# A change to a kernel

A Trainium2 kernel in raw Bass. Each change is traced through the code before it is run; then its result is given, and at the end why.

## The inputs

From the reference program:

~~~python
D_MODEL = 1024
BATCH = 1
SEQ = 256
DEPTH = 1
CHUNK = 64
D_POOL = D_MODEL // 2
POOL_WINDOWS = (2, 4, 8, 16)
POOL_GROUPS = len(POOL_WINDOWS)
POOL_GROUP_DIM = D_POOL // POOL_GROUPS
D_CONV = D_MODEL // 2
CONV_WIDTH = 3
D_IN = D_POOL + 3 * D_CONV + 2 * D_MODEL
N_KEYS = 128
N_EXPERTS = N_KEYS * N_KEYS
PEER_HEADS = 8
PEER_QUERY_DIM = 256
PEER_HALF = PEER_QUERY_DIM // 2
PEER_TOPK = 16
PEER_TOKEN_BLOCK = 128
RMS_EPS = 1e-6
HEAD_DIM = 64
MIX_WIDTH = D_MODEL
RWKV_WIDTH = MIX_WIDTH // 2
MOBA_WIDTH = MIX_WIDTH - RWKV_WIDTH
RWKV_HEADS = RWKV_WIDTH // HEAD_DIM
MOBA_HEADS = MOBA_WIDTH // HEAD_DIM
DECAY_LORA = max(32, int(round(1.8 * D_MODEL ** 0.5 / 32)) * 32)
AAA_LORA = max(32, int(round(1.8 * D_MODEL ** 0.5 / 32)) * 32)
GATE_LORA = max(32, int(round(0.6 * D_MODEL ** 0.8 / 32)) * 32)
RWKV_LN_EPS = 64e-5
RWKV_PROJ = 3 * RWKV_WIDTH + DECAY_LORA + AAA_LORA + GATE_LORA
MOBA_PROJ = 3 * MOBA_WIDTH
IN_COLS = RWKV_PROJ + MOBA_PROJ
TOP_K = 4
def setup_inputs(seed=0):
    out = dict(first_inputs(seed))
    for name, value in second_inputs(seed + 1).items():
        if name != "x":
            out[name + "_2"] = value
    return out
def setup_inputs(seed=0):
    import zlib
    import numpy as np
    out = dict(_drawn_inputs(seed))
    spreads = {}
    factors = {'pool_scale': 2.718,
     'norm1_g_2': 3.817,
     'rwkv_w_up_2': 8.0,
     'rwkv_k_k_2': 36.216,
     'rwkv_k_a_2': 3.604,
     'rwkv_ln_g_2': 38.848,
     'rwkv_ln_b_2': 64.0,
     'q_norm_g_2': 6.982,
     'k_norm_g_2': 7.706,
     'b_router_2': 45.304,
     'b_gate_up_2': 64.0,
     'b_down_2': 190.288,
     'norm2_g_2': 8.0}
    for name, (base, spread) in spreads.items():
        noise = np.random.default_rng([zlib.crc32(name.encode()), seed]).standard_normal(out[name].shape)
        drawn = base * np.exp(spread * noise) if base else spread * noise
        out[name] = __import__('jax').numpy.asarray(drawn.astype(out[name].dtype))
    for name, factor in factors.items():
        out[name] = (out[name] * factor).astype(out[name].dtype)
    return out
~~~

## The kernel

This version passes the check below. Parts that the changes do not touch are left out, as marked.

~~~python
from contextlib import ExitStack
import numpy as np
import concourse.bass as bass
from concourse import mybir
F32 = mybir.dt.float32
U32 = mybir.dt.uint32
I32 = mybir.dt.int32
ALU = mybir.AluOpType
ACT = mybir.ActivationFunctionType
AX_X = mybir.AxisListType.X
P = 128
D = 1024
T = 256
TT = T // P
# ... lines 15 to 24 left out
HK = HEADS * TOPK
# ... lines 26 to 32 left out
HD = 64
# ... lines 34 to 68 left out
def stream_order():
# ... lines 70 to 76 left out
    for tt in range(TT):
# ... lines 78 to 80 left out
        seq += [("o2", i, tt) for i in range(N_O2)]
    return seq
STREAM = stream_order()
AT = {c: n for n, c in enumerate(STREAM)}
LAID = list(dict.fromkeys(c[:2] for c in STREAM))
ROW = {c: n for n, c in enumerate(LAID)}
C_BR, C_O1, C_Q, C_KEYS = (AT[k, 0] for k in ("br", "o1", "q", "keys"))
# ... lines 88 to 99 left out
PICKS = TT * HK
# ... lines 101 to 103 left out
LAST_PICK = {b: max(c for c in range(PICKS) if c % GB == b) for b in range(GB)}
# ... lines 105 to 112 left out
PIECES_BY = [min(2 * c + 2, PIECES) + max(0, c + 1 - SELECT_AT) for c in range(PICKS)]
# ... lines 114 to 144 left out
assert max(SLOT.values()) < PICKS
# ... lines 146 to 172 left out
def ada_runs(i):
    runs = [[0, 1]]
    for g in range(1, 4):
        if slot_of(AT["ada", 4 * i + g]) == slot_of(AT["ada", 4 * i + g - 1]) + 1:
# ... lines 177 to 188 left out
M_GROUP, M_LORA, M_GUP, M_ROUTER = 0, 512, 1024, 2048
N_MATS = M_ROUTER + KD * NE
def build(nc, xd, stream, colsd, matsd, rowsd, badad, expert_uv, w_gate_up, w_down, bias_moe, out):
    with ExitStack() as ctx:
# ... lines 193 to 200 left out
        mats = gates_mats[:, 2 * D:2 * D + N_MATS]
# ... lines 202 to 210 left out
        ident2 = sb("ident2", [P, HD])
        late = sb("late", [P, 2 * P])
        before = late[:, 0:P]
# ... lines 214 to 222 left out
        arena = sb("arena", [P, AR])
        psum = ctx.enter_context(nc.psum_tensor("psum", [P, 8, 512], F32))
        def area(at, *dims, parts=P):
            n = int(np.prod(dims))
            assert at + n <= AR, (at, dims)
            v = arena[0:parts, at:at + n]
            if len(dims) == 2:
                v = v.rearrange("p (a b) -> p a b", a=dims[0])
            if len(dims) == 3:
                v = v.rearrange("p (a b c) -> p a b c", a=dims[0], b=dims[1])
            return v
# ... lines 234 to 241 left out
        u_pad = area(11264, POOL_G, PADW)
        q_a = area(12352, POOL_G, PADW)
        q_b = area(13440, POOL_G, PADW)
        cnt = area(14528, POOL_G, T)
        few = cnt[:, :, 0:16]
        pT = area(15552, POOL_G, T)
        aT = area(16576, POOL_G, T)
        cv = area(17600, 4, 2 + T)
        cT = area(18632, 4, T)
        mT = area(11264, KD, T)
        gffn = area(14528, D)
        h2 = [area(0, D), area(17536, D)]
        gfin = area(18560, D)
        h2T = area(2048, KD, T)
        qT = [area(15552, 2 * PAIR, T), area(8192, 2 * PAIR, T)]
        S = area(4096, TT, HP, NK)
        cand = area(1024, PAIR, TOPK * TOPK)
        eq = area(1536, PAIR * TOPK, TOPK)
        sm = 13312
        top_s = area(sm, PAIR, 2, TOPK)
        top_i = area(sm + 64, PAIR, 2, TOPK).bitcast(U32)
        top_f = area(sm + 128, PAIR, 2, TOPK)
        fin_s = area(sm + 192, PAIR, TOPK)
        fin_p = area(sm + 224, PAIR, TOPK).bitcast(U32)
        pos_u = area(sm + 256, 2, PAIR * TOPK).bitcast(U32)
        pos_f = area(14336, 2, PAIR * TOPK)
        sel_f = area(14400, 2, PAIR * TOPK)
        diag = area(19584, 4, 64)
        peer_i = area(19904, TT, HK).bitcast(U32)
        peer_h = late[:].rearrange("p (a k) -> p a k", a=TT)
        ada_sum = area(0, 2, 4, CW)
        brow = gates_mats[:, 512:2048].rearrange("p (i c) -> p i c", i=N_PARTS)
        rows_of = [area(20160 + CHUNK * i, 2, D) for i in range(OWN)]
        rows_of += [ring[:, i, :].rearrange("p (u d) -> p u d", u=2) for i in G_SLOTS]
        stat_c = sb("stat_c", [P, KD])
        gsm = sb("gsm", [P, 4, HEADS])
        peer_g = sb("peer_g", [P, TT, HK])
        full_st = area(19656, 2, P)
        full_ts = peer_g[:, 0, :]
        def tiles(at0, at1, *dims):
            return [area(at0, *dims), area(at1, *dims)]
        xn3 = tiles(0, 17536, D)
        hT3 = tiles(3584, 18560, KD, P)
        mk = area(1024, 4, T)
        mv = area(2048, TT, W2)
        dist = area(17280, T)
        ymT = tiles(3072, 16384, 4, P)
        mq = tiles(6656, 19584, 4, P)
        msq = tiles(7168, 17536, 2, 4 * P)
        mrs = tiles(8192, 11264, 2, 4 * P)
        sc = [area(7168, NH, P), area(17536, NH, T)]
        prT = [[area(8192 + 512 * i, 4, 1, P) for i in range(2)], tiles(1024, 17536, 4, TT, P)]
        PT1 = P + 1
        pt = tiles(4608, 4096, 15, PT1)
        ps = tiles(9216, 6032, 15, P)
        r_, k_, v_ = ([s[:, 4 * i:4 * i + 4, :] for s in ps] for i in range(3))
        wd = tiles(11136, 7952, 4, P)
        aa = tiles(11648, 8464, 4, P)
        kk = tiles(12160, 8976, 4, P)
        t1 = tiles(12672, 9488, 4, P)
        t2 = tiles(13184, 10000, 4, P)
        pc = tiles(13696, 10512, 4, P)
        gg = tiles(14208, 13312, 4, P)
        bon = tiles(14720, 13824, 4, P)
        bt = tiles(15232, 14336, 4, P)
        kt_ = tiles(15744, 14848, 4, P)
        ar = tiles(16256, 15360, 4, 2, P)
        restart = tiles(0, 11024, P)
        tok = tiles(3584, 3072, 4, W2)
        wu = tiles(5632, 5120, NH, P)
        gr = tiles(6656, 6144, 2, NH, 2 * CL)
        nts = tiles(7680, 7168, NH, CL)
        si = tiles(7936, 7424, NH, 2, CL)
        pw_t = tiles(8448, 7936, NH, CL)
        az = tiles(8704, 8192, NH, 2, HD)
        phi = tiles(11776, 11264, P // CL, 4, HD)
        qt = tiles(9728, 9216, 4, P)
        yT = tiles(15232, 14336, 4, P)
        dn = tiles(5632, 7168, 4, P)
        dsq = tiles(6144, 7680, 4, P)
# ... lines 322 to 329 stand in the diff
        gmoe = area(9216, 512)
        xs = area(6144, W2)
        xT = area(6656, 4, P)
        ag = area(7168, 512)
        au = area(7680, 512)
        sg = area(8192, 512)
        act_t = area(8704, 4, P)
        ye = sg
        sct = area(9728, TT, P)
        oh = area(9984, TT, CAP)
        ohw = area(10112, TT, 2 * CAP)
        sel_e = area(10368, CAP)
        bmoe = area(10496, D)
        m0 = 11520
        lg = peer_g[:, 0, 64:64 + TT * NE].rearrange("p (a e) -> p a e", a=TT)
        eqe = area(m0 + 64, TT, NE)
        wts = area(m0 + 192, TT, NE)
        rank = area(m0 + 256, TT, NE + 1)
        wsum = area(m0 + 392, 2, TT)
        most = area(10432, 1)
        most_i = area(10433, 1).bitcast(I32)
        mx = gsm[:, 0:2, :]
        top8 = peer_g[:, 0, 48:48 + 8 * TT].rearrange("p (a b) -> p a b", a=TT)
        pl = peer_g[:, 0, 0:4 * NC].rearrange("p (a b) -> p a b", a=4)
        shifted_col = peer_g[:, 0, 4 * NC:4 * NC + 15].unsqueeze(2)
        loaded_c = sem("loaded_c")
        loaded_x = [sem(f"loaded_x{i}") for i in range(TT)]
        loaded_p = sem("loaded_p")
        loaded_rows = sem("loaded_rows")
        consts = sem("consts")
        const_step = sem("const_step")
        landed = [sem(f"landed{i}") for i in range(SLOTS)]
        chunk_done = sem("chunk_done")
        vec_step = sem("vec_step")
        ms_ready = sem("ms_ready")
        std_ready = sem("std_ready")
        xn_ready = [sem(f"xn_ready{i}") for i in range(4)]
        turned = [sem(f"turned{i}") for i in range(4)]
        hT_ready = [sem(f"hT_ready{i}") for i in range(4)]
        cb_sig = sem("cb_sig")
        ada_summed = sem("ada_summed")
        ada_row = sem("ada_row")
        mod_mm = sem("mod_mm")
        mod_out = sem("mod_out")
        ev_ready = sem("ev_ready")
        z_out = sem("z_out")
        p_ready = sem("p_ready")
        group_mm = sem("group_mm")
        a_ready = sem("a_ready")
        c_ready = sem("c_ready")
        br_mm = sem("br_mm")
        m_ready = sem("m_ready")
        x_mid = sem("x_mid")
        part_mm = sem("part_mm")
        q_mm = sem("q_mm")
        q_out = sem("q_out")
        s_mm = sem("s_mm")
        s_out = sem("s_out")
        exp_in = sem("exp_in")
        exp_out = sem("exp_out")
        gate_made = sem("gate_made")
        idx_ready = sem("idx_ready")
        row_in = [sem(f"row_in{i}") for i in range(GB)]
        dot_done = sem("dot_done")
        weight_step = sem("weight_step")
        diag_ready = sem("diag_ready")
        v_done = sem("v_done")
        stored = sem("stored")
        mb_out = sem("mb_out")
        rw_out = sem("rw_out")
        msq_ready = sem("msq_ready")
        msum_mm = sem("msum_mm")
        m_norm = sem("m_norm")
        mqk_ready = sem("mqk_ready")
        sc_mm = sem("sc_mm")
        sc_read = sem("sc_read")
        mexp_in = sem("mexp_in")
        mexp_out = sem("mexp_out")
        prob_ready = sem("prob_ready")
        pr_mm = sem("pr_mm")
        prT_ready = sem("prT_ready")
        pv_mm = sem("pv_mm")
        ym_ready = sem("ym_ready")
        ps_ready = sem("ps_ready")
        lora_in = sem("lora_in")
        lora_mm = sem("lora_mm")
        sig_out = sem("sig_out")
        dec_out = sem("dec_out")
        ksq_ready = sem("ksq_ready")
        ksum_mm = sem("ksum_mm")
        kn_in = sem("kn_in")
        log_ready = sem("log_ready")
        knorm_out = sem("knorm_out")
        rkk_ready = sem("rkk_ready")
        bon_mm = sem("bon_mm")
        tilde = sem("tilde")
        tok_mm = sem("tok_mm")
        tok_ready = sem("tok_ready")
        gram_mm = sem("gram_mm")
        gram_out = sem("gram_out")
        nt_mm = sem("nt_mm")
        nt_out = sem("nt_out")
        ps_mm = sem("ps_mm")
        ps_out = sem("ps_out")
        pt_mm = sem("pt_mm")
        pt_out = sem("pt_out")
        ix_out = sem("ix_out")
        wu_mm = sem("wu_mm")
        wu_out = sem("wu_out")
        q2_out = sem("q2_out")
        yp_mm = sem("yp_mm")
        fg_mm = sem("fg_mm")
        fg_out = sem("fg_out")
        st_mm = sem("st_mm")
        st_out = sem("st_out")
        ys_mm = sem("ys_mm")
        ys_out = sem("ys_out")
        ln_mm = sem("ln_mm")
        ln_sq = sem("ln_sq")
        ln_norm = sem("ln_norm")
        y_done = sem("y_done")
        router_mm = sem("router_mm")
        gmoe_moved = sem("gmoe_moved")
        wr_out = sem("wr_out")
        hT_more = sem("hT_more")
        picks_ready = sem("picks_ready")
        count_ready = sem("count_ready")
        loaded_b = sem("loaded_b")
        oh_ready = sem("oh_ready")
        ohw_ready = sem("ohw_ready")
        sel_ready = sem("sel_ready")
        g_mm = sem("g_mm")
        xs_ready = sem("xs_ready")
        xt_mm = sem("xt_mm")
        xT_ready = sem("xT_ready")
        gu_mm = sem("gu_mm")
        xt_scaled = sem("xt_scaled")
        up_ready = sem("up_ready")
        rk_made = sem("rk_made")
        gate_ready = sem("gate_ready")
        gu_read = sem("gu_read")
        sg_ready = sem("sg_ready")
        act_ready = sem("act_ready")
        at_mm = sem("at_mm")
        actT_ready = sem("actT_ready")
        y_mm = sem("y_mm")
        ye_ready = sem("ye_ready")
        sct_mm = sem("sct_mm")
        sct_ready = sem("sct_ready")
        sum_mm = sem("sum_mm")
        acc_done = sem("acc_done")
        out_ready = sem("out_ready")
        def uses(n):
            return 16 * sum(slot_of(m) == slot_of(n) for m in range(n + 1))
        def slot(n):
            return ring[:, slot_of(n), :]
        def wide(n):
            return slot(n).rearrange("p (k c) -> p k c", k=KD)
# ... lines 488 to 494 stand in the diff
        def place(at):
            if at in in_arena:
                return area(in_arena[at], 2, CHUNK)
            if at == GATES_MATS:
                return gates_mats[:, 0:2 * CHUNK].rearrange("p (a c) -> p a c", a=2)
            lo, hi = in_ring[at]
            return ring[:, lo:hi + 1:hi - lo, :]
        def pair_in(at):
            others = sorted(in_arena) + [GATES_MATS]
            if at in others:
                n_sem = list(in_ring.values())[others.index(at)][1]
            else:
                n_sem = in_ring[at][0]
            return landed[n_sem], 16 * sum(slot_of(n) == n_sem for n in range(C_MOE))
        def last_pass_place(q):
            return ((NE - 1) * E_PAIRS + q) % PLACES
        def further_passes(eng, work):
            eng.wait_ge(count_ready, 1)
            count = eng.value_load(most_i[0:1, 0:1], min_val=0, max_val=T)
            with eng.If(count > CAP):
                with eng.Fori(1, PASSES) as p:
                    with eng.If(count > p * CAP):
                        work(p)
        block = ctx.enter_context(nc.Block())
        @block.sync
        def _(sp):
            for tt in range(TT):
                sp.dma_start(xres[:, tt, :], xd[tt * P:(tt + 1) * P, :]).then_inc(loaded_x[tt], 16)
            sp.dma_start(cols[:], colsd).then_inc(loaded_c, 16)
            held = {}
            for n in LOADS:
                if C_MB + N_GATHER <= n < C_MB + N_GATHER + GR:
                    sp.wait_ge(v_done, LAST_PICK[RING_ORDER[n - C_MB - N_GATHER]] + 1)
                elif slot_of(n) in held:
                    sp.wait_ge(chunk_done, held[slot_of(n)] + 1)
                if n == C_MB + N_FIRST:
                    sp.wait_ge(v_done, PICKS - LEFT)
                held[slot_of(n)] = n
                kind = STREAM[n][:2]
                width = KD * LAST if kind == ("rw", N_RW - 1) else CHUNK
                sp.dma_start(slot(n)[:, 0:width], stream[ROW[kind], :, 0:width]).then_inc(landed[slot_of(n)], 16)
            def pair(e, q, at):
                if q < GU_PAIRS:
                    src = w_gate_up[e, q * 2 * P:(q + 1) * 2 * P, :].rearrange("(p i) c -> p i c", i=2)
                else:
                    r = (q - GU_PAIRS) * 4 * P
                    src = w_down[e, r:r + 4 * P, :].rearrange("(p i k) c -> p i (k c)", i=2, k=2)
                sp.dma_start(place(at), src).then_inc(pair_in(at)[0], 16)
            for m in range(PLACES):
# ... lines 544 to 556 stand in the diff
                else:
                    sp.wait_ge(chunk_done, AT["o2", N_O2 - 1, TT - 1] + 1)
                pair(m // E_PAIRS, m % E_PAIRS, m)
            for m in range(PLACES, AHEAD * E_PAIRS):
                sp.wait_ge(chunk_done, C_MOE + (m - PLACES + 1))
                pair(m // E_PAIRS, m % E_PAIRS, m % PLACES)
            with sp.Fori(0, (NE - AHEAD) // ROUND) as i:
                for k in range(ROUND * E_PAIRS):
                    m = AHEAD * E_PAIRS + k
                    sp.wait_ge(chunk_done, i * (ROUND * E_PAIRS) + (C_MOE + m - PLACES + 1))
                    pair(i * ROUND + m // E_PAIRS, m % E_PAIRS, m % PLACES)
            def experts(p):
                with sp.Fori(0, NE) as e:
                    for q in range(E_PAIRS):
                        sp.wait_ge(chunk_done, (p * NE + e) * E_PAIRS + (C_MOE + q - E_PAIRS + 1))
                        pair(e, q, last_pass_place(q))
            further_passes(sp, experts)
            sp.wait_ge(out_ready, 1)
            for tt in range(TT):
                sp.dma_start(out[tt * P:(tt + 1) * P, :], xres[:, tt, :]).then_inc(stored, 16)
            sp.wait_ge(stored, 16 * TT)
        @block.gpsimd
        def _(pool):
            made = [0]
            def make(ins):
                made[0] += 1
                ins.then_inc(const_step, 1)
                pool.wait_ge(const_step, made[0])
            def number(out, pattern, base=0, by_row=0):
                return pool.iota(out, pattern, base=base, channel_multiplier=by_row,
                                 allow_small_or_imprecise_dtypes=True)
            def keep(m, src, pattern, op, base=0, by_row=0):
                return pool.affine_select(out=m, in_=src, compare_op=op, fill=0.0, base=base, pattern=pattern,
                                          channel_multiplier=by_row)
            make(pool.memset(ident[:], 0.0))
            make(pool.memset(ones[:], 1.0))
            make(pool.affine_select(out=ident[:], in_=ident[:], compare_op=ALU.not_equal, fill=1.0, base=0,
                                    pattern=[[-1, P]], channel_multiplier=1))
            make(pool.memset(gates_mats[:, 0:2 * D], 0.0))
            make(number(few, [[0, POOL_G], [1, 16]], base=1))
            for g in range(POOL_G):
                make(pool.memset(cnt[:, g, 16:], 0.5 ** (g + 1)))
            make(number(iota16[:], [[1, TOPK]]))
            make(pool.memset(stat[:, 6:7], EPS))
            make(pool.memset(stat[:, 7:8], LN_EPS))
            make(number(iota_e[:], [[1, NE + 1]]))
            make(number(bias_of[:], [[0, CAP]], by_row=1))
            hb = headblk[:].rearrange("p (b c) -> p b c", b=2)
            make(keep(hb, ones[:].rearrange("p (b c) -> p b c", b=2), [[-HD, 2], [0, HD]], ALU.is_ge, by_row=1))
            make(keep(hb, hb, [[HD, 2], [0, HD]], ALU.is_ge, base=HD - 1, by_row=-1))
            in_chunks = [[-CL, P // CL], [0, CL]]
            for m, op in ((0, ALU.is_gt), (1, ALU.is_ge)):
                mm = full_st[:, m, :]
                make(keep(mm, ones[:], [[1, P]], op, by_row=-1))
                mm = mm.rearrange("p (b c) -> p b c", c=CL)
                make(keep(mm, mm, in_chunks, ALU.is_ge, by_row=1))
            mm = full_ts
            make(keep(mm, ones[:], [[-1, P]], ALU.is_gt, by_row=1))
            mm = mm.rearrange("p (b c) -> p b c", c=CL)
            make(keep(mm, mm, [[CL, P // CL], [0, CL]], ALU.is_ge, base=CL - 1, by_row=-1))
            pool.sem_inc(consts, 1)
            for c in range(PICKS):
                b, tt, k = c % GB, c // HK, c % HK
                if c in IDX_AT:
                    pool.wait_ge(idx_ready, IDX_AT[c])
                if c >= GB:
                    pool.wait_ge(v_done, c - GB + 1)
                elif b >= OWN:
                    pool.wait_ge(chunk_done, max(n for n in range(C_MB) if slot_of(n) == G_SLOTS[b - OWN]) + 1)
                pool.indirect_dma_start(rows_of[b].rearrange("p u d -> p (u d)"), None, expert_uv,
                                        bass.IndirectOffsetOnAxis(peer_i[:, tt, k:k + 1], 0)).then_inc(row_in[b], 16)
                if c == HK:
                    make(number(dist, [[1, T]], base=-P, by_row=-1))
                    pool.affine_select(out=dist, in_=dist, compare_op=ALU.is_ge, fill=NEG, base=P, pattern=[[-1, T]],
                                       channel_multiplier=1).then_inc(consts, 1)
            pool.wait_ge(v_done, PICKS)
            make(number(iota_slot, [[0, 2], [1, CAP]], base=1))
            keep(before, ones[:], [[1, P]], ALU.is_gt, by_row=-1).then_inc(consts, 1)
        @block.scalar
        def _(act):
# ... lines 637 to 664 left out
            act.dma_start(mats, matsd).then_inc(loaded_p, 16)
# ... lines 666 to 681 left out
            for n in range(N_Z):
                act.wait_ge(chunk_done, AT["z", n] + 1)
# ... lines 684 to 686 left out
                elif n < 8:
# ... lines 688 to 725 left out
            def weight(c):
# ... lines 727 to 736 left out
                if c >= 4:
                    act.wait_ge(v_done, c - 3)
                act.activation(diag[:, c % 4, :], ident2[:], ACT.Copy,
                               scale=peer_w[:, 0, c % 4:c % 4 + 1]).then_inc(diag_ready, 1)
            def attention(tt):
# ... lines 742 to 744 left out
                for q, dst in enumerate((mq[tt], mk[:, :, a:b], mv[:, tt, :].rearrange("p (a t) -> p a t", a=4))):
                    yield "mb%d.1" % (2 * q + 1)
                    act.wait_ge(chunk_done, AT["mb", MB_ORDER[2 * q + 1], tt] + 1)
# ... lines 748 to 751 left out
                act.activation(mrs[tt], psum[:, B0:B0 + 2, :], ACT.Ln, scale=1.0 / HD, bias=stat[:, 6:7]).then_inc(m_norm, 1)
# ... lines 753 to 756 left out
                for h in range(NH):
                    act.activation(sc[tt][:, h, :], sc[tt][:, h, :], ACT.Exp, scale=float(HD) ** -0.5,
# ... lines 759 to 768 left out
            def mixer(tt):
# ... lines 770 to 782 left out
                def columns(q):
                    i = RW_ORDER[2 * q]
                    act.wait_ge(chunk_done, AT["rw", RW_ORDER[2 * q + 1], tt] + 1)
# ... lines 786 to 836 left out
                act.activation(drs[tt], psum[:, 2, :].rearrange("p (a t) -> p a t", a=4), ACT.Ln, scale=1.0 / HD,
# ... lines 838 to 859 left out
            for c in range(PICKS):
# ... lines 861 to 877 left out
            act.wait_ge(ys_mm, 2 * TT)
# ... lines 879 to 899 left out
        def _(dve):
# ... lines 901 to 943 left out
            def ada_part(i):
                first = AT["ada", 4 * i]
# ... lines 946 to 948 left out
                if i >= 2:
                    dve.wait_ge(chunk_done, AT["ada", 4 * (i - 2) + 3] + 1)
# ... lines 951 to 966 left out
            def ada_rows(i):
                dve.wait_ge(chunk_done, AT["ada", 4 * i + 3] + 1)
# ... lines 969 to 1021 left out
            def mixed_in(tt):
                for m in range(N_O1 // 2):
                    if tt == 0:
                        dve.wait_ge(part_mm, m + 1)
                    else:
                        dve.wait_ge(chunk_done, C_O1 + 2 * m + 2)
# ... lines 1028 to 1041 left out
            dve.tensor_tensor(ident2[:], ident[:, 0:HD], ident[:, HD:P], ALU.add).then_inc(gate_made, 1)
# ... lines 1043 to 1142 left out
            def attention(tt):
# ... lines 1144 to 1157 left out
                for j in range(tt + 1):
                    yield "mscore%d" % j
                    dve.wait_ge(sc_mm, tt + j + 1)
                    for par in range(2):
                        for i in range(heads):
                            c = heads * j + i
                            slope = float(HD) ** 0.5 * 2.0 ** -(2 * c + par + 1)
# ... lines 1165 to 1170 left out
                dve.tensor_scalar(mx[:, 0, :], mx[:, 0, :], -float(HD) ** -0.5, None, ALU.mult).then_inc(mexp_in, 1)
# ... lines 1172 to 1179 left out
            def mixer(tt):
# ... lines 1181 to 1190 left out
                dve.wait_ge(v_done, (tt + 1) * HK)
# ... lines 1192 to 1230 left out
                else:
                    dve.wait_ge(router_mm, 1)
                    dve.tensor_tensor(brow_r[:], brow_r[:], psum[:, 3, 0:NE], ALU.add).then_inc(wr_out, 1)
                    for n in range(KD):
                        w = mats[:, M_ROUTER + n * NE:M_ROUTER + (n + 1) * NE]
# ... lines 1236 to 1319 left out
                if tt == 0:
                    ordered(dve.memset(states[0], 0.0))
# ... lines 1322 to 1371 left out
                for j, b0 in enumerate(FG_BANK[0::2]):
# ... lines 1373 to 1375 left out
                    dve.tensor_tensor(phi[tt][:, 2 * j:2 * j + 2, :, :], f,
                                      ident2[:].unsqueeze(1).unsqueeze(1).to_broadcast([P, 2, 4, HD]),
                                      ALU.add).then_inc(fg_out, 1)
                def half(t, j):
                    return t[:, :, HD * j:HD * j + HD].rearrange("p c (s t) -> p s c t", s=2)
                def y_half(j, at):
                    return psum[:, Y_BANK[2 * j]:Y_BANK[2 * j] + 2, at:at + P].rearrange("p s (c t) -> p s c t", c=4)
                for c in range(P // CL):
                    yield "st%d" % c
                    g = tt * (P // CL) + c
                    if g < NC - 1:
                        dve.wait_ge(st_mm, g + 1)
                        dve.tensor_tensor(states[g + 1], psum[:, FG_BANK[c], T:2 * T].rearrange("p (a i) -> p a i", a=4),
                                          pl[:, :, g:g + 1].to_broadcast([P, 4, HD]), ALU.mult).then_inc(st_out, 1)
                    if c == 2:
                        yield "yp"
                        dve.wait_ge(yp_mm, tt + 1)
                        for j in range(2):
                            dve.tensor_tensor(half(qt[tt], j), y_half(j, 0), half(ar[tt][:, :, 1, :], j),
                                              ALU.add).then_inc(q2_out, 1)
                yield "ys"
                for j in range(2):
                    dve.wait_ge(ys_mm, 2 * tt + j + 1)
# ... lines 1399 to 1402 left out
                ordered(dve.scalar_tensor_tensor(dn[tt], bank4(0), -1.0 / HD, yT[tt], ALU.mult, ALU.add))
# ... lines 1404 to 1413 left out
                for m in range(N_O2 // 2):
                    yield "or%d" % (2 * m + 1)
                    dve.wait_ge(chunk_done, AT["o2", 2 * m + 1, tt] + 1)
# ... lines 1417 to 1440 left out
            for c in range(PICKS):
# ... lines 1442 to 1526 left out
        def _(pe):
# ... lines 1528 to 1560 left out
            def ada(i):
# ... lines 1562 to 1566 left out
                for g in range(4):
                    pe.matmul(psum[32 * g:32 * g + 32, 6 + i % 2, 0:CW], ones[:, 0:32], ada_sum[:, i % 2, g, :],
                              start=True, stop=True).then_inc(chunk_done, 1)
# ... lines 1570 to 1582 left out
            def groups():
# ... lines 1584 to 1586 left out
                for g in range(POOL_G):
                    last = pe.matmul(psum[:, GROUP_BANK[g], (g % 2) * T:(g % 2) * T + T],
                                     mats[:, M_GROUP + g * P:M_GROUP + (g + 1) * P], pT[:, g, :], start=True, stop=True)
# ... lines 1590 to 1592 left out
            for n in range(N_Z):
                if n >= 4:
                    pe.wait_ge(z_out, n - 3)
                elif n >= 2:
                    pe.wait_ge(hT_ready[0], 4 * n - 4)
                channels(AT["z", n], hT, 2 + n % 4).then_inc(chunk_done, 1)
# ... lines 1599 to 1606 left out
            def branches(tt, ks):
                ts = slice(tt * P, (tt + 1) * P)
                for k in ks:
# ... lines 1610 to 1615 left out
                    elif k == 0:
                        pe.wait_ge(z_out, N_Z)
                    for b, act_in in ((0, aT), (1, cT)):
                        w = slot(C_BR + 2 * pair + b).rearrange("p (k c) -> p k c", k=4)
                        for q in range(4):
                            last = pe.matmul(psum[:, 2 + k % 4, b * P:(b + 1) * P], w[:, q, (k % 4) * P:(k % 4 + 1) * P],
                                             act_in[:, q, ts], start=(q == 0), stop=(q == 3))
                            if tt and k == 4 and b == 0 and q == 0:
                                last.then_inc(chunk_done, 1)
                        if tt and k % 4 == 3 and b == 0:
                            last.then_inc(chunk_done, 1)
                    last.then_inc(br_mm, 1)
            def mixed_out(tt):
                pe.wait_ge(m_ready, KD * (tt + 1))
                for n in range(N_O1):
                    if tt == 0:
                        chunk(C_O1 + n)
                    for k in range(KD):
# ... lines 1634 to 1636 left out
                        if tt and n == 0 and k == 0:
                            last.then_inc(chunk_done, 1)
                    if tt:
                        last.then_inc(chunk_done, 1)
                    elif n % 2:
                        last.then_inc(part_mm, 1)
            def query_block(u, i):
# ... lines 1644 to 1657 left out
                elif i == 1 and tt == TT - 1:
                    last.then_inc(chunk_done, 1)
            def key_scores(u):
# ... lines 1661 to 1665 left out
                for i in range(4):
# ... lines 1667 to 1669 left out
                    if i == 0 and tt == TT - 1:
                        last.then_inc(chunk_done, 1)
                last.then_inc(s_mm, 1)
                if u == len(UNITS) - 1:
                    pe.wait_ge(s_mm, len(UNITS) + 1)
                    pe.sem_inc(chunk_done, 1)
# ... lines 1676 to 1683 left out
            def weighted(c):
# ... lines 1685 to 1693 left out
                last.then_inc(v_done, 1)
# ... lines 1695 to 1706 left out
            def attention(tt):
                nkt = tt + 1
                B0, B1 = MBANK[tt]
                for p, i in enumerate(MB_ORDER):
                    n = AT["mb", i, tt]
# ... lines 1712 to 1731 left out
                    last.then_inc(chunk_done, 1)
# ... lines 1733 to 1739 left out
                for j in range(nkt):
# ... lines 1741 to 1744 left out
                    for i in range(heads):
                        c = heads * j + i
                        for par in range(2):
                            rows = slice(HD * par, HD * par + HD)
# ... lines 1749 to 1764 left out
                for c in range(4):
                    for kt in range(nkt):
                        for par in range(2):
                            h = 2 * c + par
                            last = pe.matmul(psum[HD * par:HD * par + HD, B0, c * P:(c + 1) * P],
                                             mv[:, kt, h * HD:(h + 1) * HD], prT[tt][par][:, c, kt, :],
                                             start=(kt == 0), stop=(kt == nkt - 1), skip_group_check=True)
                last.then_inc(pv_mm, 1)
            def mixer(tt):
# ... lines 1774 to 1777 left out
                if tt == 0:
                    yield "wr"
                    for k in range(KD):
                        last = pe.matmul(psum[:, 3, 0:NE], modcols[:, 2, k:k + 1].to_broadcast([P, P]),
                                         mats[:, M_ROUTER + k * NE:M_ROUTER + (k + 1) * NE],
                                         start=(k == 0), stop=(k == KD - 1))
                    last.then_inc(router_mm, 1)
                for p, i in enumerate(RW_ORDER):
                    n = AT["rw", i, tt]
# ... lines 1787 to 1808 left out
                    last.then_inc(chunk_done, 1)
                    if p == 3:
                        yield "lora"
                        pe.wait_ge(lora_in, 3 * tt + 1)
                        for c in range(4):
                            for i, rows in ((0, slice(0, 64)), (1, slice(64, 128))):
                                last = pe.matmul(psum[:, i, c * P:(c + 1) * P], mats[rows, M_LORA + c * P:M_LORA + (c + 1) * P],
# ... lines 1816 to 1832 left out
                for c in range(4):
                    o = psum[:, 2, c * P:(c + 1) * P]
                    pe.matmul(o, mats[:, M_GUP + c * P:M_GUP + (c + 1) * P], ps[tt][:, 13, :], start=True, stop=False)
                    last = pe.matmul(o, mats[0:LAST, M_GUP + W2 + c * P:M_GUP + W2 + (c + 1) * P], ps[tt][0:LAST, 14, :],
# ... lines 1837 to 1847 left out
                for i, src in enumerate((bt[tt], kt_[tt])):
# ... lines 1849 to 1855 left out
                    for c in range(4):
                        for ch in range(P // CL):
                            ts = chunk_rows(ch)
                            for par in range(2):
                                rows = slice(HD * par, HD * par + HD)
# ... lines 1861 to 1865 left out
                for c in range(4):
                    for ch in range(P // CL):
                        ts = chunk_rows(ch)
                        for par in range(2):
                            rows = slice(HD * par, HD * par + HD)
# ... lines 1871 to 1904 left out
                within(0, gr[tt][:, 1, :, 0:CL], lambda ts, h: v_tok[ts, h, :], HD).then_inc(wu_mm, 1)
# ... lines 1906 to 1914 left out
                for c in range(4):
                    yield "fg%d" % c
                    pe.wait_ge(wu_out, 3 * tt + 3)
                    for i in range(3):
                        for ch in range(P // CL):
                            rows = slice(CL * ch, CL * ch + CL)
                            for par in range(2):
                                h = 2 * c + par
                                hs = slice(h * HD, (h + 1) * HD)
                                x, y = ((wu[tt][rows, h, 0:HD], tok[tt][rows, 1, hs]),
                                        (tok[tt][rows, 1, hs], wu[tt][rows, h, HD:P]),
                                        (tok[tt][rows, 2, hs], tok[tt][rows, 3, hs]))[i]
                                at = (T if i else 0) + c * HD
                                last = pe.matmul(psum[HD * par:HD * par + HD, FG_BANK[ch], at:at + HD], x, y, start=(c == 0 and i == 0),
# ... lines 1929 to 1931 left out
                def by_chunk(off, lhs, rhs, first):
                    for c in range(4):
                        for ch in range(P // CL):
                            ts = chunk_rows(ch)
                            for par in range(2):
                                last = pe.matmul(psum[HD * par:HD * par + HD, Y_BANK[ch], off + c * CL:off + (c + 1) * CL],
# ... lines 1938 to 1940 left out
                for ch in range(P // CL):
                    yield "st%d" % ch
                    g = tt * (P // CL) + ch
                    if g < NC - 1:
# ... lines 1945 to 1947 left out
                        for c in range(4):
                            for par in range(2):
                                rows = slice(HD * par, HD * par + HD)
                                at = T + c * HD
                                last = pe.matmul(psum[rows, FG_BANK[ch], at:at + HD], phi[tt][rows, ch, c, :],
                                                 states[g][rows, c, :], start=False, stop=True, skip_group_check=True)
                        last.then_inc(st_mm, 1)
                    if ch == 2:
                        yield "q2"
                        by_chunk(0, wu[tt][:, :, 0:HD], gr[tt][:, 0, :, CL:], lambda c: c == 0)
                        yield "yp"
                        by_chunk(P, v_tok, gr[tt][:, 1, :, CL:], lambda c: False)
                        by_chunk(P, wu[tt][:, :, HD:P], gr[tt][:, 0, :, CL:], lambda c: False).then_inc(yp_mm, 1)
                yield "ys"
                pe.wait_ge(q2_out, 2 * tt + 2)
                for ch in range(P // CL):
# ... lines 1964 to 1966 left out
                    for c in range(4):
                        for par in range(2):
                            rows = slice(HD * par, HD * par + HD)
                            last = pe.matmul(psum[rows, Y_BANK[ch], P + c * CL:P + (c + 1) * CL],
                                             states[tt * (P // CL) + ch][rows, c, :], qt[tt][rows, c, ts],
                                             start=False, stop=True, skip_group_check=True)
                    if ch % 2:
                        last.then_inc(ys_mm, 1)
# ... lines 1975 to 1984 left out
                for n in range(N_O2):
# ... lines 1986 to 1989 left out
                    for k in range(4):
                        last = pe.matmul(psum[:, OUT_BANK[tt] + n // 2, (n % 2) * CW:(n % 2 + 1) * CW], yT[tt][:, k, :],
                                         wide(AT["o2", n, tt])[:, k, :], start=False, stop=(k == 3), skip_group_check=True)
                    last.then_inc(chunk_done, 1)
# ... lines 1994 to 2010 left out
                for k in range(KD):
# ... lines 2012 to 2015 left out
                    last = pe.matmul(psum[:, 3, 0:NE], hT4[:, k, :], mats[:, M_ROUTER + k * NE:M_ROUTER + (k + 1) * NE],
                                     start=(k == 0), stop=(k == KD - 1))
                last.then_inc(router_mm, 1)
            def output(tt):
                for n in range(N_O2):
                    yield "om%d" % n
                    chunk(AT["o2", n, tt])
# ... lines 2023 to 2026 left out
                    for k in range(4):
                        pe.matmul(psum[:, OUT_BANK[tt] + n // 2, (n % 2) * CW:(n % 2 + 1) * CW], ymT[tt][:, k, :],
                                  wide(AT["o2", n, tt])[:, 4 + k, :], start=(n % 2 == 0 and k == 0), stop=False,
                                  skip_group_check=True)
            first = [started(attention(0)), started(mixer(0)), started(output(0))]
            for c in range(PICKS):
# ... lines 2033 to 2051 left out
            def front_gather(f, frees=False):
                pe.wait_ge(oh_ready, f + 1)
                for tt in range(TT):
                    for h in range(2):
                        last = pe.matmul(psum[CAP * h:CAP * h + CAP, 2, :], oh[:, tt, :], xn4[:, tt, h * 512:(h + 1) * 512],
                                         start=(tt == 0), stop=(tt == TT - 1))
                        if frees and tt == h == 0:
                            last.then_inc(chunk_done, 1)
# ... lines 2060 to 2072 left out
            def expert(it, f, pair):
                pe.wait_ge(xT_ready, f + 1)
                for kt in range(GU_CHUNKS):
# ... lines 2076 to 2084 left out
                    if kt % 2 and kt < GU_CHUNKS - 1:
                        last.then_inc(chunk_done, 1)
# ... lines 2087 to 2102 left out
                for q in range(DN_CHUNKS):
# ... lines 2104 to 2113 left out
                    if q % 2 and q < DN_CHUNKS - 1:
                        last.then_inc(chunk_done, 1)
# ... lines 2116 to 2119 left out
                for tt in range(TT):
                    for h in range(2):
# ... lines 2122 to 2124 left out
                        if tt == 0 and h == 0:
                            last.then_inc(chunk_done, 1)
# ... lines 2127 to 2159 left out
def kernel(**inputs):
# ... lines 2161 to 2181 left out
    parts = {
# ... lines 2183 to 2185 left out
        "mb": chunks(w2[:, :MB]), "rw": np.concatenate([chunks(w2[:, MB:]), last]), "o2": chunks(a["w_out_2"][0])}
# ... lines 2187 to 2202 left out
    mats = np.concatenate([group, lora, gup, router], axis=1)
# ... lines 2204 to 2208 left out
    arrays = {
        "x": a["x"][0], "stream": stream, "cols": cols, "mats": mats, "rows": rows, "bada": bada,
# ... lines 2211 to 2220 left out
~~~

## The check

Each version is built for the chip and then run in the instruction-level simulator with its race detector on. The run must end, and the outputs must be finite and agree with the reference within bounds. A version can fail by a data race, a semaphore race, a deadlock, NaN or inf, wrong values, a read of memory that it has not written, or a refusal by the build. The simulator fills memory that was never written with NaN and refuses most reads of bytes that still belong to an earlier tile.

## Change 1, to the kernel above

~~~diff
--- before.py
+++ after.py
@@ -322,8 +322,9 @@
         drs = tiles(6656, 8192, 4, P)
         ga_t = tiles(7680, 6656, 512)
         state_a = [mats[:, 256 * i:256 * i + 256].rearrange("p (a b) -> p a b", a=4) for i in range(2)]
-        states = [area(256 * i, 4, HD) for i in range(3)] + [state_a[0], state_a[1], state_a[0], area(16896, 4, HD),
-                                                            area(20096, 4, HD)]
+        state_b = [mats[:, M_LORA + 256 * i:M_LORA + 256 * i + 256].rearrange("p (a b) -> p a b", a=4) for i in range(2)]
+        states = [area(256 * i, 4, HD) for i in range(3)] + [state_a[0], state_a[1], state_a[0], state_b[0],
+                                                            state_b[1]]
         xn4 = area(0, TT, D)
         hT4 = area(8192, KD, P)
         gmoe_first = gates[:, 1, 0:512]
@@ -488,7 +489,7 @@
         def slots_of(j):
             return sorted((slot_of(C_MOE + j), slot_of(C_MOE + j + 1)))
         in_ring = {at: slots_of(2 * i) for i, at in enumerate((0, 1, 2, 3, 7, 8))}
-        in_arena = {4: 2048, 5: 20160, 6: 16064, 9: 11968}
+        in_arena = {4: 20160, 5: 2048, 6: 16064, 9: 11968}
         GATES_MATS = len(in_ring) + len(in_arena)
         PLACES = GATES_MATS + 1
         assert ROUND * E_PAIRS % PLACES == 0 and (NE - AHEAD) % ROUND == 0
@@ -544,13 +545,11 @@
                 if m in in_ring:
                     sp.wait_ge(chunk_done, max(n for n in range(C_MOE) if slot_of(n) in in_ring[m]) + 1)
                 elif m == 4:
+                    sp.wait_ge(v_done, PICKS)
+                elif m in (5, 6):
                     sp.wait_ge(pv_mm, TT)
                     sp.wait_ge(yp_mm, TT)
                     sp.wait_ge(fg_mm, 4 * TT)
-                elif m == 5:
-                    sp.wait_ge(ys_mm, 2 * TT)
-                elif m == 6:
-                    sp.wait_ge(chunk_done, AT["o2", 0, TT - 1] + 1)
                 elif m == GATES_MATS:
                     sp.wait_ge(gmoe_moved, 1)
                     sp.wait_ge(router_mm, TT + 1)
~~~

### Trace

1. Hunks, in order.
 - Hunk 1: `states[6]` and `states[7]` move from `area(16896, 4, HD)` and `area(20096, 4, HD)` to `state_b[0]` and `state_b[1]`, which are mats columns 512..768 and 768..1024 (M_LORA = 512).
 - Hunk 2: place 4 moves from arena 2048 to 20160, and place 5 from 20160 to 2048. Places 6 (16064) and 9 (11968) keep their addresses.
 - Hunk 3: the load for m=4 now waits only for `v_done` ≥ PICKS. Both m=5 and m=6 wait for `pv_mm` ≥ 2, `yp_mm` ≥ 2 and `fg_mm` ≥ 8. The `ys_mm` ≥ 4 wait of m=5 and the wait of m=6 on `chunk_done` for o2 chunk 0 of tile 1 are gone.

2. Do the new states overwrite live LoRA weights? NC = 8, with four chunks per tile. `states[g + 1]` is written by DVE after `dve.wait_ge(st_mm, g + 1)`. `states[6]` is written at g=5 and `states[7]` at g=6, both in mixer(1). The printed readers of M_LORA are the "lora" matmuls at p == 3 of each mixer, and those of mixer(1) stand before its st matmuls. The Trainium skill's TensorE page states that matmuls start and complete in program order, so `st_mm` ≥ 6 implies that the lora reads are over. The DMA that fills mats comes long before. The view is [128, 4, 64] fp32 in SBUF, a legal DVE output and matmul operand.

3. Who overwrites mats later? The GATES_MATS place is `gates_mats[:, 0:2 * CHUNK]`. `rows_of` views CHUNK as 2 × 1024, so it is 4096 columns, that is gates plus mats 0..2048. This includes both `state_b` areas. Its load waits for `router_mm` ≥ 3. The third increment follows the logits of tile 1, after the ys matmuls that read states[7] on the same PE stream. Every state read is therefore complete.

4. Place 4 at 20160..24256. The named owners there are the OWN entries of `rows_of` and, before the change, the tail of states[7] (20096..20352), which has left. mq[1] is 19584..20096 and peer_i is 19904..20160, so both stop in time. `v_done` = PICKS comes from the last `weighted` matmul. Each gather landed before its use, and the weights depend on the dots, so the buffers are idle. The narrower wait suffices as far as the printed areas show. Lines 234 to 241 are left out, and nothing is taken from them.

5. Semaphore of each place. `others` is [4, 5, 6, 9, 10] before and after, so `pair_in(4)` still takes the second slot of in_ring[0] and `pair_in(5)` that of in_ring[1]. The loads m=0 and m=1 already waited for every stream use of those slots. An earlier m=4 increment cannot satisfy an old stream wait on that semaphore. PE is handed the same numbering by `place`.

6. Place 5 at 2048..6144 has the waits that place 4 had at this address. The residents in tile 1 are:
 - mv 2048..3072, last read by the pv matmuls;
 - tok[1] 3072..5120, read by fg and yp;
 - wu[1] 5120..6144, read by fg, q2 and yp.
 `pv_mm`, `fg_mm` and `yp_mm` cover all three. ymT[0] lies at 3072 but belongs to tile 0, before tok[1] is filled.

7. Place 6 covers 16064..20160. Which tile 1 buffers meet it?
 - ymT[1], 16384..16896;
 - sc[1], msq[1] and prT[1][1], from 17536 up;
 - mq[1], 19584..20096;
 - ar[1], 15360 + 4·2·128 = 16384, so 15360..16384.
 The score and probability buffers end with pv. The tail of ar[1], 16064..16384, and ymT[1] need more.

8. ar[1] by hand. In `tiles(16256, 15360, 4, 2, P)`, `ar[1][:, c, 1, :]` starts at 15360 + 256c + 128:
 - c=0: 15488..15616;
 - c=2: 16000..16128;
 - c=3: 16256..16384.
 The slice of c=2 meets place 6 in 16064..16128, and all of c=3 lies inside it.
 The reader on DVE is `dve.wait_ge(yp_mm, tt + 1)` followed by `dve.tensor_tensor(half(qt[tt], j), y_half(j, 0), half(ar[tt][:, :, 1, :], j), ALU.add).then_inc(q2_out, 1)`. `half` takes 64 columns of every c, for j=0 and j=1. So this read begins only after `yp_mm` reaches 2, on all 128 partitions.

9. Does anything hold the DMA until that read ends? SP waits for `yp_mm` ≥ 2, the very increment that releases the DVE read. `fg_mm` = 8 comes from the fg matmuls, earlier on PE than yp. Neither follows `q2_out`. In the passing code, m=6 waited for o2 chunk 0 of tile 1, which PE completes after `pe.wait_ge(q2_out, 2 * tt + 2)`; that closed the pair. The order is now missing, and q2_out is not waited for by SP.

10. Could an indirect wait close it?
 - The loads m=0..3 wait for stream chunks in their ring slots. Those at 7 and 8 are later ring pairs, nearest the final o2 chunks, and come after m=6. The exact SLOTS value is not printed, so this is likely but not shown.
 - `pv_mm` = 2 would help only if attention(1) finished its pv after DVE's read. The PE schedule of lines 2033 to 2051 is left out. The separate buffers of attention(1) and mixer(1) suggest interleaving, with pv needed before the om matmuls.
 - The DMA of m=5 before it adds no completion wait on SP.

11. ymT[1] has the same shape of doubt. It is written after pv, on its way to `ym_ready`, and read by om0..om3. The new waits order m=6 behind those reads only if PE issues all om matmuls before yp, and that order is in unseen lines. It adds risk but is not needed for the finding.

12. `ys_mm` ≥ 4 guarded the old states[7] at 20096, which no longer lies there. No deadlock arises, since every new wait names a count that the PE stream reaches without the experts' weights.

13. Weighing. The state move, place 4 and place 5 close. Place 6 does not: the SP write to 16064..16384 and DVE's read of ar[1] both start from `yp_mm` = 2 with nothing between them. The race detector should report it before any wrong qt value reaches the output. The remaining way to pass is a hidden schedule that puts pv or a ring wait later. The forecast is a data race.

Verdict before the run: it fails with a data race (chance of passing: 11 in 100).

### Result

The version failed with a data race.

~~~text
RaceCondition: Single-core race (core 0)
WRITE(arena) without proper synchronization with prior op READ(arena) which is DVE instruction #1358, but this WRITE is only synchronized with DVE instructions through #1356. The current op is SDMA packets on HWDGE queue of SP (qSPDynamicHW) engines 0,1,2,3,4,5,6,7,8,9,10,11,12,13,14,15 (#102 on engine 0).
Prior Instruction I-6254 : DVE TensorTensor wait:S[yp_mm]>=2 out=[dt.float32@arena_set+9216:[[24256, 128], [32, 2], [128, 4], [1, 32]]] in=[dt.float32@psum_set:[[4096, 128], [512, 2], [1, 128]], dt.float32@arena_set+15488:[[24256, 128], [32, 2], [256, 4], [1, 32]]] op=AluOpType.add  update:S[q2_out]++1
Current Instruction I-247 :  SP DMACopy wait:S[fg_mm]>=8 out=[dt.float32@arena_set+16064:[[24256, 128], [1, 4096]]] in=[dt.float32@in_w_gate_up_set+2097152:[[4096, 128], [1, 4096]]] queue=qSPDynamicHW mode=Copy oob_is_err=True cce_op=AluOpType.bypass single_packet=False ant_dge_precooked=True  update:S[landed6]+=16
~~~

## Trying a fix

Steps 8 and 9 found it. I-6254 is the j=0 `q2_out` add, reading `ar[1]` from 15488; I-247 is the m=6 load into 16064. The deleted m=6 wait on `chunk_done`, restored, covers this read; it also covers `ymT[1]`, which `q2_out` alone may not.

~~~diff
--- before.py
+++ after.py
@@ -547,8 +547,10 @@
                 elif m == 4:
                     sp.wait_ge(v_done, PICKS)
-                elif m in (5, 6):
+                elif m == 5:
                     sp.wait_ge(pv_mm, TT)
                     sp.wait_ge(yp_mm, TT)
                     sp.wait_ge(fg_mm, 4 * TT)
+                elif m == 6:
+                    sp.wait_ge(chunk_done, AT["o2", 0, TT - 1] + 1)
                 elif m == GATES_MATS:
                     sp.wait_ge(gmoe_moved, 1)
~~~

Tile 1's o2 chunk 0 completes on PE after its wait for both `q2_out` increments, so the load follows both DVE reads. Place 6 kept its address and regains the wait of the passing code. The new state areas, the swapped places and the early m=4 load remain. A left-out resident at 20160 or a hidden reader of the LoRA columns could still race, but steps 2 to 6 make that unlikely. The wait needs no expert weights, so no deadlock is expected. Chance of passing: 88 in 100.

The patched version passed the check.

The pass confirms that the restored wait orders the load after both reads of `ar[1]`; the patched version was not run on a chip. It cures the fault, with more order than this read needs: waiting for `q2_out` ≥ 4 would cover it. Given up is place 6's earlier load. That the wait "also covers `ymT[1]`" rests on the left-out order of om1 to om3. The `state_b` move and place 4's early load passed only together with the rest.

## Why change 1 failed

The rule comes from the message and the code: a DMA write needs a wait that follows another engine's earlier read of the same bytes, and counts that merely release the reader do not follow it. Before the change, o2 chunk 0 supplied it, because PE completes that chunk after `pe.wait_ge(q2_out, 2 * tt + 2)`.

A chip could be harmed: the Trainium skill's architecture page says that engines synchronise only through semaphores, so expert weights could land in `ar[1]` before or during the read, and `qt` could then be wrong (not run).

The trace in hindsight. The forecast before the first run was right. Steps 8 and 9 decided it. The reported j = 0 read meets place 6 only in c = 3, at 16256..16320; the c = 2 overlap, 16064..16128, belongs to j = 1.

Step 6 is false where it says "The residents in tile 1 are" mv, tok[1] and wu[1]: pt[1] covers 4096..6031 and ps[1] starts at 6032. Step 7 likewise omits dist, 17280..17536, xn3[1], 17536..18560, and hT3[1], 18560..19584.

Steps 10 and 11 leaned on left-out PE order. The first result settles that no indirect wait covered the read. Whether the changed waits would also have exposed ymT[1] stays open: the patched version restores the old wait of m=6, and the check found no race there.

To carry over. When a DMA's wait on a late consumer is replaced by waits on earlier increments, check every engine that such an increment releases to read or write the same bytes; the DMA needs that access's own completion increment or something after it.
